# A change to a kernel

A Trainium2 kernel in raw Bass. Each change is traced through the code before it is run; then its result is given, and at the end why.

## The inputs

From the reference program:

~~~python
D_MODEL = 1024
BATCH = 1
SEQ = 512
DEPTH = 1
DEC_BATCH = 8
DEC_SEQ = 4
PAST_LEN = 4096
PAGE_SIZE = 128
RWKV_HEADS = 8
RWKV_HEAD_DIM = 64
RWKV_WIDTH = RWKV_HEADS * RWKV_HEAD_DIM
LORA_W = 64
LORA_A = 64
LORA_V = 32
LORA_G = 128
RWKV_SPLITS = (RWKV_WIDTH, 2 * RWKV_WIDTH, 3 * RWKV_WIDTH, 3 * RWKV_WIDTH + LORA_W, 3 * RWKV_WIDTH + LORA_W + LORA_A)
RWKV_COLS = 3 * RWKV_WIDTH + LORA_W + LORA_A + LORA_G
GN_EPS = RWKV_HEAD_DIM * 1e-5
CONV_WIDTH = 31
CONV_CH = 512
CONV_BUF = CONV_WIDTH - 1
N_MEM = 256
MEM_HEADS = 4
MEM_HEAD_DIM = 128
MEM_WIDTH = MEM_HEADS * MEM_HEAD_DIM
N_BRANCH = 3
OFF_GLU = RWKV_COLS
OFF_Q = OFF_GLU + 2 * CONV_CH
OFF_GATE = OFF_Q + MEM_WIDTH
IN_COLS = OFF_GATE + N_BRANCH * D_MODEL
N_EXPERTS = 128
TOP_K = 8
D_EXPERT = 256
D_SHARED = 256
ROUTED_SCALE = 2.5
MOE_BLOCK = 64
LN_EPS = 1e-5
ALPHA = (2 * DEPTH) ** 0.25
BETA = (8 * DEPTH) ** -0.25
kernel_name = 'rwkv7_conformer_memattn_moe_deepnorm_step'
~~~

The reference program's inputs, by name, type and shape:

~~~text
x_prompt: float32 [1, 512, 1024]
x_sample: float32 [8, 4, 1024]
state_wkv: float32 [1, 8, 8, 64, 64]
state_shift: float32 [1, 8, 1024]
state_conv: float32 [1, 8, 30, 512]
cache_mem_k: float32 [1, 8, 256, 4, 128]
cache_mem_v: float32 [1, 8, 256, 4, 128]
mem_prompt: float32 [1, 256, 1024]
w_in: float32 [1, 1024, 6400]
w_in_vmix: float32 [0, 1024, 32]
mu_shift: float32 [1, 1792]
mu_vmix: float32 [0, 32]
w0: float32 [1, 512]
w_up: float32 [1, 64, 512]
a0: float32 [1, 512]
a_up: float32 [1, 64, 512]
v0: float32 [0, 512]
v_up: float32 [0, 32, 512]
g_up: float32 [1, 128, 512]
k_k: float32 [1, 512]
k_a: float32 [1, 512]
r_k: float32 [1, 8, 64]
lnx_g: float32 [1, 512]
lnx_b: float32 [1, 512]
w_o_a: float32 [1, 512, 1024]
conv_w: float32 [1, 31, 512]
conv_b: float32 [1, 512]
cn_g: float32 [1, 512]
cn_b: float32 [1, 512]
w_o_b: float32 [1, 512, 1024]
w_mem_kv: float32 [1, 1024, 1024]
w_o_c: float32 [1, 512, 1024]
w_out: float32 [1, 1024, 1024]
ln1_g: float32 [1, 1024]
ln1_b: float32 [1, 1024]
ln2_g: float32 [1, 1024]
ln2_b: float32 [1, 1024]
w_router: float32 [1, 1024, 128]
b_router: float32 [1, 128]
w_e1: float32 [1, 128, 1024, 256]
w_e3: float32 [1, 128, 1024, 256]
w_e2: float32 [1, 128, 256, 1024]
w_s1: float32 [1, 1024, 256]
w_s3: float32 [1, 1024, 256]
w_s2: float32 [1, 256, 1024]
~~~

## The kernel

This version passes the check below. Parts that the changes do not touch are left out, as marked.

~~~python
from contextlib import ExitStack
import concourse.bass as bass
from concourse import mybir
F32 = mybir.dt.float32
U32 = mybir.dt.uint32
I32 = mybir.dt.int32
ALU = mybir.AluOpType
ACT = mybir.ActivationFunctionType
AX = mybir.AxisListType
ds = bass.ds
P = 128
D = 1024
KD = D // P
SEQ, BS, TS = 512, 8, 4
SB = TS + 1
NS = BS * SB
NT = SEQ + NS
# ... lines 18 to 20 left out
HD = 64
CH = 64
# ... lines 23 to 41 left out
NTT = len(TILES)
# ... lines 43 to 67 left out
class Memory:
    def __init__(self, nc, ctx):
        self.nc, self.ctx, self.sems = nc, ctx, {}
        self.arena = self.sb("arena", [P, ARENA])
# ... lines 72 to 86 left out
        self.ps = [ctx.enter_context(nc.psum_tensor(f"bank{i}", [P, 512], F32)) for i in range(8)]
# ... lines 88 to 101 left out
    def at(self, offset, *shape):
# ... lines 103 to 106 left out
        v = self.arena[:, offset:offset + n]
# ... lines 108 to 116 left out
def stage_load(nc, m, io):
# ... lines 118 to 141 left out
    with nc.Block() as block:
# ... lines 143 to 168 left out
        def _(pool):
            pool.memset(m.ident[:], 1.0)
            pool.drain()
            pool.affine_select(out=m.ident[:], in_=m.ident[:], compare_op=ALU.is_equal, fill=0.0, base=0,
# ... lines 173 to 190 left out
            pool.affine_select(out=m.fold[0:HD, :], in_=m.fold[0:HD, :], compare_op=ALU.is_equal, fill=0.0, base=0,
                               pattern=[[-1, HD]], channel_multiplier=1)
            pool.affine_select(out=m.fold[HD:P, :], in_=m.fold[HD:P, :], compare_op=ALU.is_equal, fill=0.0, base=0,
                               pattern=[[-1, HD]], channel_multiplier=1)
            pool.drain()
            pool.affine_select(out=m.upper[:, 0, :], in_=m.upper[:, 0, :], compare_op=ALU.is_gt, fill=0.0, base=0,
                               pattern=[[1, P]], channel_multiplier=-1)
            pool.affine_select(out=m.upper[:, 1, :], in_=m.upper[:, 1, :], compare_op=ALU.is_ge, fill=0.0, base=0,
                               pattern=[[1, P]], channel_multiplier=-1)
            pool.affine_select(out=m.lower[:], in_=m.lower[:], compare_op=ALU.is_gt, fill=0.0, base=0,
                               pattern=[[-1, P]], channel_multiplier=1)
            pool.iota(m.slot[:], pattern=[[0, 2], [1, SLOTS]], base=0, channel_multiplier=0, allow_small_or_imprecise_dtypes=True)
            pool.iota(m.row[:], pattern=[[P, NTT]], base=0, channel_multiplier=1, allow_small_or_imprecise_dtypes=True)
            pool.drain()
            pool.affine_select(out=m.valid[:], in_=m.valid[:], compare_op=ALU.is_gt, fill=0.0, base=NS,
                               pattern=[[0, 1]], channel_multiplier=-1)
            pool.drain()
            for j in range(KW):
                for h in range(2):
                    cols = spread[:, h * HD:(h + 1) * HD]
                    pool.affine_select(out=cols, in_=cols, compare_op=ALU.not_equal, fill=1.0, base=-32 * j - 16 * h,
                                       pattern=[[0, HD]], channel_multiplier=1)
                pool.drain()
            for b in range(BS):
                pool.affine_select(out=m.valid[:], in_=m.valid[:], compare_op=ALU.not_equal, fill=0.0, base=-SB * b,
                                   pattern=[[0, 1]], channel_multiplier=1)
                pool.drain()
            pool.sem_inc(s_const, 1)
# ... lines 219 to 302 left out
def piece(q, first, every, count):
    i, rest = divmod(q - first, every)
    return i if rest == 0 and 0 <= i < count else None
def stage_front(nc, m, io):
# ... lines 307 to 327 left out
    up, down, before = m.at(O_UP, KW, SEQ), m.at(O_DOWN, KW, SEQ), cum
# ... lines 329 to 347 left out
    with nc.Block() as block:
# ... lines 349 to 438 left out
        def _(pe):
# ... lines 440 to 578 left out
            def prepare(q):
                for g, (at, bank) in enumerate(LORA_AT):
                    if at == q:
# ... lines 582 to 585 left out
                        if bank == 2:
# ... lines 587 to 593 left out
                        for h, (a, b) in enumerate(halves):
                            mm = pe.matmul(m.ps[bank + h][:, 0:HALF], w_wa[r, j * P:(j + 1) * P], proj[r, T_WA, 1 + a:1 + b],
# ... lines 596 to 605 left out
                for j, (at, bank) in enumerate(OUTGATE_AT):
                    if at == q:
# ... lines 608 to 614 left out
                        for h, (a, b) in enumerate(halves):
                            mm = pe.matmul(m.ps[bank + h][:, 0:HALF], w_g[:, j * P:(j + 1) * P], proj[:, T_G, 1 + a:1 + b],
                                           start=True, stop=True)
                        mm.then_inc(s_g, 1)
                for j, (at, bank) in enumerate(SPREAD_AT):
                    if at == q:
# ... lines 621 to 629 left out
                        for h, (a, b) in enumerate(halves):
                            mm = pe.matmul(m.ps[bank + h][:, 0:HALF], spread[32 * j:32 * j + 32, :],
                                           norm[32 * j:32 * j + 32, a:b], start=True, stop=True)
                        mm.then_inc(s_back, 1)
                for j, (at, bank) in enumerate(BONUS_AT):
                    if at == q:
# ... lines 636 to 640 left out
                        for h, (a, b) in enumerate(halves):
                            mm = pe.matmul(m.ps[bank + h][:, 0:HALF], m.heads[:, :], terms[j % 2][:, a:b], start=True, stop=True)
# ... lines 643 to 664 left out
        def _(act):
            act.sem_inc(s_free, 2)
            def copy_tiles(first, tile, count, func):
                with act.Fori(0, count // 2) as i:
                    for u in range(2):
                        act.wait_ge(s_mm, 2 * i + first + u + 1)
                        act.activation(proj[:, ds(2 * i + tile + u, 1), 1:1 + HALF], m.ps[2 * u][:, 0:HALF], func)
                        act.activation(proj[:, ds(2 * i + tile + u, 1), 1 + HALF:PW], m.ps[2 * u + 1][:, 0:HALF], func)\
                           .then_inc(s_ev, 1)
                        act.wait_ge(s_ev, 2 * i + first + u + 1)
                        act.sem_inc(s_free, 1)
# ... lines 676 to 743 left out
            def prepare(q):
# ... lines 745 to 749 left out
                for g, (at, bank) in enumerate(LORA_AT):
                    if at == q:
                        j, out, vec = g // 2, (rate, agate)[g % 2], (V_W0, V_A0)[g % 2]
                        act.wait_ge(s_lora, g + 1)
                        for h, (a, b) in enumerate(halves):
                            last = act.activation(out[:, j, a:b], m.ps[bank + h][:, 0:HALF], ACT.Sigmoid,
                                                  bias=m.vec[:, vec + j:vec + j + 1])
                        last.then_inc(s_lc, 1)
                for j, (at, bank) in enumerate(OUTGATE_AT):
                    if at == q:
                        act.wait_ge(s_g, j + 1)
                        for h, (a, b) in enumerate(halves):
                            last = act.activation(outg[:, j, a:b], m.ps[bank + h][:, 0:HALF], ACT.Copy)
# ... lines 763 to 799 left out
        def _(dve):
# ... lines 801 to 822 left out
            for j in range(KW):
                cols = sample_cols(conv[:, j, SEQ:NT])
                dve.tensor_scalar(cols, cols, m.vec[:, V_CB + j:V_CB + j + 1], None, ALU.add)
# ... lines 826 to 876 left out
            def spread_product(j, bank):
                dve.wait_ge(s_back, j + 1)
                for h, (a, b) in enumerate(halves):
                    last = dve.tensor_tensor(kkey[:, j, a:b], m.ps[bank + h][:, 0:HALF], kkey[:, j, a:b], ALU.mult)
# ... lines 881 to 888 left out
            def prepare(q):
# ... lines 890 to 920 left out
                for j, (at, bank) in enumerate(SPREAD_AT):
                    if at == q:
                        spread_product(j, bank)
# ... lines 924 to 960 left out
def wkv_programs(m, io):
# ... lines 962 to 965 left out
    up, down, before = m.at(O_UP, KW, SEQ), m.at(O_DOWN, KW, SEQ), m.at(O_BEFORE, KW, NT)
# ... lines 967 to 981 left out
    LEVELS = 6
# ... lines 983 to 987 left out
    s_u, s_un, s_sa, s_sac = sem("rhs_done"), sem("rhs_copied"), sem("sa_done"), sem("sa_copied")
# ... lines 989 to 1016 left out
    def gpsimd(pool):
# ... lines 1018 to 1057 left out
        for t in range(TS):
            sample_step(t)
            pool.drain()
            pool.sem_inc(sem("sample_steps_done"), 1)
# ... lines 1062 to 1074 left out
    def tensor(pe):
# ... lines 1076 to 1079 left out
        def chunk(n, u):
# ... lines 1081 to 1090 left out
            for lv in range(LEVELS):
                for p in range(KW):
# ... lines 1093 to 1103 left out
                    cols = 128 if lv < LEVELS - 2 else 64
                    last = product(out[:, 0:cols], g[:, 2, :], g[:, 0:2].rearrange("p q t -> p (q t)")[:, 0:cols],
# ... lines 1106 to 1112 left out
            for p in range(KW):
                pe.wait_ge(s_r, 20 * n + KW * (LEVELS - 2) + p + 1)
                pe.wait_ge(s_un, 4 * n + p + 1)
                product(a(p)[:, 64:128], grown[LEVELS % 2][:, p, 0, :], rhs[:, p, :], start=True, stop=True).then_inc(s_sa, 1)
# ... lines 1117 to 1130 left out
    def scalar(act):
        def values(n, u):
            act.activation(vvec[u], val[:, :, ds(n * CH, CH)], ACT.Copy).then_inc(s_v, 1)
        def chunk(n, u, more):
            if more:
                values(n + 1, 1 - u)
            for lv in range(LEVELS - 1):
                for p in range(KW):
                    act.wait_ge(s_sq, 24 * n + KW * lv + p + 1)
                    first = 1 if lv < LEVELS - 2 else 2
                    act.activation(grown[(lv + 1) % 2][:, p, first:3].rearrange("p q t -> p (q t)"),
                                   level_bank(p, lv)[:, first * HD:3 * HD], ACT.Copy).then_inc(s_na, 1)
# ... lines 1143 to 1145 left out
            for p in range(KW):
                act.wait_ge(s_sa, 4 * n + p + 1)
                act.activation(sa[:, p, :], a(p)[:, 64:128], ACT.Copy).then_inc(s_sac, 1)
            for p in range(KW):
                act.wait_ge(s_y, 4 * n + p + 1)
                act.activation(yout[:, p, ds(n * CH, CH)], b(p)[:, 0:64], ACT.Copy).then_inc(s_yc, 1)
        act.sem_inc(s_yc, 4)
# ... lines 1153 to 1159 left out
    def vector(dve):
        def vectors(n, u):
            cols = ds(n * CH, CH)
            dve.tensor_tensor(qri[u][:, :, 0, :], kkey[:, :, cols], before[:, :, cols], ALU.mult)
            dve.tensor_tensor(bvec[u], bkey[:, :, cols], up[:, :, cols], ALU.mult)
            dve.tensor_tensor(qri[u][:, :, 1, :], rec[:, :, cols], down[:, :, cols], ALU.mult)
            dve.tensor_tensor(kvec[u], key[:, :, cols], up[:, :, cols], ALU.mult).then_inc(s_bd, 1)
        def chunk(n, u, more):
# ... lines 1168 to 1185 left out
            for p in range(KW):
                dve.tensor_scalar(sdec[:, p, :], state[:, p, :], down[:, p, ds(n * CH + CH - 1, 1)], None, ALU.mult)
            dve.drain()
            for p in range(KW):
                dve.wait_ge(s_st, 4 * n + p + 1)
                dve.wait_ge(s_sa, 4 * n + p + 1)
                dve.scalar_tensor_tensor(out=state[:, p, :], in0=a(p)[:, 128:192],
                                         scalar=down[:, p, ds(n * CH + CH - 1, 1)],
# ... lines 1194 to 1196 left out
        dve.sem_inc(s_sd, 4)
# ... lines 1198 to 1205 left out
O_MERGED = O_KKEY
assert O_MERGED + KD * NT <= O_EXT
def load_w13(sp, m, io, e, buf, sem):
    w = m.at(O_WEXP[buf], 3, 2 * D)
    for x, name in enumerate(("w_e1", "w_e3")):
        src = io[name][0][ds(e, 1)].rearrange("e (p c) n -> p (e c n)", c=KD)
        sp.dma_start(w[:, x, :], src).then_inc(sem, 16)
def load_w2(sp, m, io, e, buf, sem):
    w = m.at(O_WEXP[buf], 3, 2 * D)
    src = io["w_e2"][0][ds(e, 1)].rearrange("e (p c) n -> p (e c n)", c=2)
# ... lines 1216 to 1219 left out
def merge_programs(m, io):
# ... lines 1221 to 1238 left out
    I = KD // 2
# ... lines 1240 to 1243 left out
    def sync(sp):
        def load(x, u, tile):
            b, name, _ = order[x]
            w_o = io[name][0].rearrange("(k p) n -> p k n", p=P)
            sp.dma_start(gw[u], w_in[:, :, ds(tile * P + OFF_GATE + b * D, P)]).then_inc(sem(f"branch_weights_{u}"), 16)
            sp.dma_start(ow[u], w_o[:, :, ds(tile * P, P)]).then_inc(sem(f"branch_weights_{u}"), 16)
# ... lines 1250 to 1345 left out
    def scalar(act):
# ... lines 1347 to 1375 left out
        for j in range(KW):
            last = act.activation(conv[:, j, :], conv[:, j, :], ACT.Silu, scale=m.vec[:, V_CG + j:V_CG + j + 1],
# ... lines 1378 to 1392 left out
    def vector(dve):
        def step(x, i, u):
            s = 8 * x + 2 * i + u
            dst = merged[:, ds(2 * i + u, 1), :].rearrange("p a n -> p (a n)")
# ... lines 1397 to 1403 left out
            dve.sem_inc(s_free, 1)
# ... lines 1405 to 1410 left out
        def finish(j, cols):
            dve.tensor_scalar(yv[:, j, cols], yv[:, j, cols], m.vec[:, V_LG + j:V_LG + j + 1], m.vec[:, V_LB + j:V_LB + j + 1],
                              ALU.mult, ALU.add)
            dve.drain()
            dve.tensor_tensor(yv[:, j, cols], yv[:, j, cols], bonus[:, j, cols], ALU.add)
            dve.drain()
            dve.tensor_tensor(yv[:, j, cols], yv[:, j, cols], outg[:, j, cols], ALU.mult)
            dve.drain()
        y_p, means_p, ysq_p = yv[:, :, 0:SEQ], means[:, :, 0:SEQ], ysq[:, :, 0:SEQ]
        dve.sem_inc(s_free, 2)
# ... lines 1421 to 1470 left out
        dve.sem_inc(sem("rwkv_ready"), 1)
# ... lines 1472 to 1489 left out
O_HT = O_MERGED + KD * NT
O_INFO = O_HT + KD * NT
O_LN = O_INFO + NTT * NEP * 3
assert O_PLACE + NTT * NEP <= O_MERGED and O_LN + 2 * D <= O_TOP
O_SACT = O_MERGED
O_SSAM = O_SACT + 2 * NT
O_SSIL = O_SSAM + 2 * BS * TS
THIRD = NT // 3
O_REST = O_PLACE + NTT * NEP
O_PICK = O_REST + NTT * NE
assert O_PICK + 3 * NE <= O_MERGED
O_SMALLS = O_LN + 2 * D
assert O_SMALLS + 8 * NTT + 32 <= O_TOP
O_OH = O_TOP + 2 * WEXP
O_GATES = O_OH + 2 * NTT * P
assert O_GATES + 4 <= ARENA
O_XG = 2 * WEXP
O_XTE = O_XG + 2 * D
assert O_XTE + 2 * KD * P <= O_WS[0]
O_YG = O_SSIL + 2 * THIRD
O_HE = O_YG + 2 * D
O_SE = O_HE + DE
O_HTE = O_SE + DE
assert O_HTE + DE <= O_HT
O_RES = O_XTE + 2 * KD * P
O_W2S = O_RES + NTT * D
O_ALPHA = O_W2S + 2 * D
O_FOLD32 = O_ALPHA + P
assert O_FOLD32 + BS * TS <= O_PLACE
O_HSAM = O_SSIL
assert O_HSAM + KD * BS * TS <= O_YG
O_CSTAT, O_CJUNK = O_PLACE, O_INFO
PART = 2 * D
O_LOW = ((O_HT, O_HT + PART), (O_WEXP[0], O_WEXP[0] + PART), (O_WEXP[1], O_WEXP[1] + PART),
         (O_WEXP[0] + 2 * PART, O_WEXP[1] + 2 * PART))
O_HIGH = ((O_WEXP[2], O_WEXP[2] + PART), (O_WEXP[3], O_WEXP[3] + PART), (O_WEXP[2] + 2 * PART, O_WEXP[3] + 2 * PART), (O_XG, O_XTE))
O_SPART = O_W2S
assert O_HT + 2 * PART <= O_INFO
RES_ROWS = [P] * (NTT - 1) + [BS * TS]
LAST = (0, 1, 2, NTT - 1, 3)
# ... lines 1530 to 1536 stand in the diff
    lnp, junk, wr = m.at(O_LN, 2, D), m.at(O_JUNK, D), m.at(O_WR, KD, NE)
    ws = [m.at(o, KD, DE) for o in O_WS]
    sact, ssil = m.at(O_SACT, 2, NT), m.at(O_SSIL, 2, THIRD)
    ssam = m.at(O_SSAM, 2, BS * TS)
    stats, score = m.at(O_MSTAT, NTT, 8), m.at(O_SCORE, NTT, NE)
    place, info, bias = m.at(O_PLACE, NTT, NEP), m.at(O_INFO, NTT, NEP, 3), m.at(O_BR, NE)
    picked, counts, rest = m.at(O_OH, NTT, NE), m.at(O_OH + NTT * NE, NTT, NE), m.at(O_REST, NTT, NE)
    sel, rank, gated = (m.at(O_PICK + x * NE, NE) for x in range(3))
    top8, small = m.at(O_SMALLS, NTT, 8), m.at(O_SMALLS + 8 * NTT, 32)
    xg, yg = m.at(O_XG, 2, D), m.at(O_YG, 2, D)
    xt, onehot = m.at(O_XTE, 2, KD, P), m.at(O_OH, 2, NTT, 2, SLOTS)
    hid, sil, hidT, gates = m.at(O_HE, DE), m.at(O_SE, DE), m.at(O_HTE, 2, P), m.at(O_GATES, 4)
    weights = [m.at(o, 3, 2 * D) for o in O_WEXP]
    w13 = [w[:, 0:2, :].rearrange("p x (c n) -> p x c n", c=KD) for w in weights]
    w2 = [w[:, 2, :].rearrange("p (c n) -> p c n", c=2) for w in weights]
    sem = m.sem
    s_pick, s_pos = sem("experts_picked"), sem("queue_places")
    s_z, s_mean, s_sq = sem("z_product"), sem("z_mean"), sem("z_squares")
    s_var, s_dev, s_h = sem("z_variance"), sem("z_deviation"), sem("h_rows_ready")
    s_ht0, s_hc0, s_rt, s_rc = sem("h_turned"), sem("h_turned_copied"), sem("router_done"), sem("router_copied")
    s_sh, s_ss, s_sa = sem("shared_hidden"), sem("shared_silu"), sem("shared_act")
    s_oh, s_slot, s_idx = sem("one_hot_ready"), sem("slots_found"), sem("slot_indices_ready")
    s_in = [sem(f"rows_gathered_{v}") for v in range(2)]
    s_out = [sem(f"rows_scattered_{v}") for v in range(2)]
    s_t, s_xt = sem("pair_rows_turned"), sem("pair_rows_copied")
    s_gu, s_sil, s_hid = sem("pair_products"), sem("pair_silu"), sem("pair_hidden")
    s_ht, s_hc, s_y = sem("hidden_turned"), sem("hidden_copied"), sem("pair_output")
    s_yv, s_ya = sem("output_scaled_vector"), sem("output_scaled_scalar")
    s_w13 = [sem(f"expert_w13_{v}") for v in range(2)]
    s_w2 = [sem(f"expert_w2_{v}") for v in range(2)]
    s_rounds = sem("rounds_known")
    res, w2s, spart = m.at(O_RES, NTT, D), m.at(O_W2S, 2, D), m.at(O_SPART, PART)
    alpha, fold32, hsam = m.at(O_ALPHA, P), m.at(O_FOLD32, BS * TS), m.at(O_HSAM, KD, BS * TS)
    fstats, fjunk = m.at(O_CSTAT, NTT, 8), m.at(O_CJUNK, D)
    s_bp, s_base = sem("base_product"), sem("base_copied")
# ... lines 1572 to 1575 left out
    S = SLOTS
# ... lines 1577 to 1586 left out
    def sync(sp):
# ... lines 1588 to 1592 left out
                sp.wait_ge(s_z, NTT)
                for e in (0, 1):
                    prefetch_expert(sp, m, io, e)
            sp.wait_ge(s_h, i + 1)
            sp.dma_start(io["h_rows"][c0:c0 + n, :], z[0:n, i % 2, :]).then_inc(sem(f"h_rows_out_{i % 2}"), 16)
        for x, name in enumerate(("ln2_g", "ln2_b")):
            sp.dma_start(lnp[:, x, :], io[name][0:1, :].to_broadcast([P, D])).then_inc(sem("ln2_loaded"), 16)
        sp.wait_ge(s_oh, 1)
        sp.dma_start(w2s, io["w_s2"][0].rearrange("(k p) n -> p k n", p=P)).then_inc(sem("shared_down_loaded"), 16)
        count = rounds(sp)
        def load(r, done, v, e):
            sp.wait_ge(s_gu, NP * r + done + 1)
            for t in range(2):
                load_w13(sp, m, io, e + t, 2 * v + t, s_w13[v])
            sp.wait_ge(s_y, NP * r + done + 1)
            for t in range(2):
                load_w2(sp, m, io, e + t, 2 * v + t, s_w2[v])
        with sp.Fori(0, count) as r:
            with sp.Fori(0, NP // 2 - 1) as i:
                for v in range(2):
                    load(r, 2 * i + v, v, 4 * i + 4 + 2 * v)
            with sp.If(r < count - 1):
                for v in range(2):
                    load(r, NP - 2 + v, v, 2 * v)
        routed = io["routed_rows"].rearrange("(t k) d -> t k d", k=TOPK)
        def ranks(i, place, first, s):
            for a in range(2):
                t0 = TILES[i][0] + a * HD
                sp.dma_start(m.arena[:, place[i][a]:place[i][a] + PART],
                             routed[t0:t0 + HD, first:first + 4, :].rearrange("t (x k) d -> x t (k d)", x=2)).then_inc(s[i], 16)
        def low(i):
# ... lines 1624 to 1630 stand in the diff
        low(1)
        low(2)
        sp.wait_ge(s_out[0], (16 * NP // 2) * count + 16)
        low(3)
        sp.wait_ge(s_out[1], (16 * NP // 2) * count + 16)
        for i in range(3):
            high(i)
        sp.wait_ge(s_xt, NP * count + 1)
        sp.dma_start(spart, io["routed_rows"][SEQ * TOPK:NT * TOPK].rearrange("(b y k) d -> b y (k d)", b=BS, k=2)[:, 4:4 * SB])              .then_inc(sem("sample_ranks_loaded"), 16)
        sp.wait_ge(s_in[1], (16 * NP // 2) * count + 16)
        high(3)
        for g, i in enumerate(LAST):
            c0, n = TILES[i]
            sp.wait_ge(s_y_out, g + 1)
            if i < NTT - 1:
                sp.dma_start(io["out_y_p"][0, c0:c0 + n, :], res[:, i, :]).then_inc(sem("outputs_written"), 16)
            else:
                sp.dma_start(io["out_y_s"].rearrange("b t d -> (b t) d"), res[0:BS * TS, i, :])\
                  .then_inc(sem("outputs_written"), 16)
        sp.wait_ge(sem("outputs_written"), 16 * OUT_ALL)
    def gpsimd(pool):
        pool.memset(score[:, NTT - 1, :], 1.0).then_inc(sem("score_zeroed"), 1)
        for x, name in enumerate(("ln1_g", "ln1_b")):
            pool.dma_start(lnp[:, x, :], io[name][0:1, :].to_broadcast([P, D]))\
                .then_inc(sem("ln1_loaded"), 16)
        pool.wait_ge(sem("tile_merged"), KD)
        for i, (c0, n) in enumerate(TILES):
            if i >= 2:
                pool.wait_ge(s_mean, i - 1)
            if i < NTT - 1:
                pool.dma_start(xr[:, i % 2, :], io["x_prompt"][0, c0:c0 + n, :]).then_inc(sem(f"x_again_{i}"), 16)
# ... lines 1662 to 1673 left out
        def gather(g, v, w):
            pool.wait_ge(s_idx, g + 2)
            pool.wait_ge(s_t, g + 1)
            pool.sem_inc(sem("gathers_begun"), 1)
# ... lines 1678 to 1680 left out
        pool.sem_inc(s_t, 2)
# ... lines 1682 to 1684 left out
        with pool.Fori(0, count) as r:
            with pool.Fori(0, NP // 4) as i:
                for u in range(4):
# ... lines 1688 to 1691 left out
                    pool.sem_inc(sem("scatters_begun"), 1)
                    pool.indirect_dma_start(io["routed_rows"][:, :],
                                            bass.IndirectOffsetOnAxis(ap=m.index[:, u, 1:2], axis=0),
                                            yg[:, u % 2, :], None,
                                            bounds_check=NT * TOPK - 1, oob_is_err=False).then_inc(s_out[u % 2], 16)
    def tensor(pe):
        def product(i, ks):
            c0, n = TILES[i]
            if i >= 2 and ks[0] == 0:
                pe.wait_ge(s_mean, i - 1)
            for k in ks:
                if i == 0:
                    pe.wait_ge(sem("tile_merged"), k + 1)
                for h in range(2):
                    mm = pe.matmul(z_bank(i, h), merged[:, k, c0:c0 + n], wout[:, k, h * 512:(h + 1) * 512],
                                   start=(k == 0), stop=(k == KD - 1))
            if ks[-1] == KD - 1:
                mm.then_inc(s_z, 1)
        def turn_h(i):
            c0, n = TILES[i]
            pe.wait_ge(s_h, i + 1)
            if i >= 1:
                pe.wait_ge(s_hc0, i)
            for k in range(KD):
                mm = pe.transpose(m.ps[4 + k // 4][:, (k % 4) * n:(k % 4 + 1) * n], z[0:n, i % 2, k * P:(k + 1) * P],
                                  m.ident[0:n, 0:n])
            mm.then_inc(s_ht0, 1)
        def route(i):
            c0, n = TILES[i]
            pe.wait_ge(s_hc0, i + 1)
            if i >= 2:
                pe.wait_ge(s_rc, i - 1)
# ... lines 1724 to 1743 stand in the diff
            for j in range(2):
                pe.matmul(bank, sact[:, j, cols] if n == P else ssam[:, j, :], w2s[:, j, h * 512:(h + 1) * 512],
                          start=(j == 0), stop=False)
            for k in range(4):
                mm = pe.matmul(bank[:, k * P:(k + 1) * P], hT[:, 4 * h + k, cols] if n == P else hsam[:, 4 * h + k, :], alpha,
                               start=False, stop=(k == 3))
            mm.then_inc(s_bp, 1)
        def fold(i, place, s):
            high = place is O_HIGH
            pe.wait_ge(s[i], 32)
            for h in range(2):
                for k in range(2):
                    for a in range(2):
                        part = m.at(place[i][a], PART)
                        mm = pe.matmul(final_bank(i, h)[a * HD:(a + 1) * HD, :], m.fold[:, :],
                                       part[:, k * D + h * 512:k * D + (h + 1) * 512],
                                       start=(not high and k == 0), stop=(high and k == 1))
            if high:
                mm.then_inc(s_all, 1)
        def find_slots(g, n, v):
            pe.wait_ge(s_oh, g + 1)
            pe.wait_ge(s_idx, g + 1)
            for i in range(NTT):
                mm = pe.matmul(p_slot[:, 0:6], onehot[:, v, i].rearrange("p e s -> p (e s)"),
                               info[:, i, ds(2 * n, 2), :].rearrange("p e x -> p (e x)"), start=(i == 0), stop=(i == NTT - 1))
            mm.then_inc(s_slot, 1)
        def turn(v):
            for c in range(KD):
                mm = pe.transpose(p_turn[c // 4][:, (c % 4) * P:(c % 4 + 1) * P], xg[:, v, c::KD], m.ident[:, :])
            mm.then_inc(s_t, 1)
        first, second = range(KD // 2), range(KD // 2, KD)
        pe.wait_ge(sem("w_out_loaded"), 32)
        product(0, range(KD))
        product(1, range(KD))
        turn_h(0)
        pe.wait_ge(sem("router_loaded"), 16)
        for i in range(2, NTT):
            product(i, first)
            route(i - 2)
            product(i, second)
            turn_h(i - 1)
        route(NTT - 2)
        pe.wait_ge(sem("shared_loaded"), 32)
        pe.wait_ge(s_mean, NTT - 1)
        shared(0, 0)
        turn_h(NTT - 1)
        route(NTT - 1)
        shared(1, 0)
        pe.wait_ge(s_hc0, NTT)
        pe.wait_ge(s_pick, 4)
        pe.matmul(m.ps[4][:, :], m.upper[:, 0, :], picked[:, 0:4, :].rearrange("p a n -> p (a n)"), start=True, stop=False)
        pe.matmul(m.ps[4][:, :], m.ones[:, :], counts[:, 0:4, :].rearrange("p a n -> p (a n)"), start=False, stop=True)\
          .then_inc(s_pos, 1)
        pe.wait_ge(s_pick, NTT)
        pe.matmul(m.ps[5][:, 0:NE], m.upper[:, 0, :], picked[:, 4, :], start=True, stop=False)
        pe.matmul(m.ps[5][:, 0:NE], m.ones[:, :], counts[:, 4, :], start=False, stop=True)
        pe.matmul(m.ps[5][:, NE:2 * NE], m.ones[:, :], counts[:, 4, :], start=True, stop=False)
        pe.matmul(m.ps[5][:, NE:2 * NE], m.ones[:, :], picked[:, 4, :], start=False, stop=True).then_inc(s_pos, 1)
        pe.wait_ge(s_mean, NTT)
        pe.wait_ge(s_rc, NTT - 1)
        shared(0, 1)
# ... lines 1805 to 1816 stand in the diff
                    n = 2 * i + v
                    pe.wait_ge(s_w13[v], (64 * NP // 2) * r + 64 * i + 64)
                    pe.wait_ge(s_xt, NP * r + n + 1)
                    for c in range(KD):
                        for t in range(2):
                            mm = pe.matmul(p_gu[t * S:(t + 1) * S, :], xt[:, v, c, t * S:(t + 1) * S],
                                           w13[2 * v + t][:, :, c, :], start=(c == 0), stop=(c == KD - 1))
                    mm.then_inc(s_gu, 1)
                    pe.wait_ge(s_in[1 - v], (16 * NP // 2) * r + 16 * i + 16 * v + 16)
                    turn(1 - v)
                    pe.wait_ge(s_hid, NP * r + n + 1)
                    for j in range(2):
                        mm = pe.transpose(p_ht[:, j * P:(j + 1) * P], hid[:, j::2], m.ident[:, :])
                    mm.then_inc(s_ht, 1)
                    find_slots(NP * r + n + AHEAD, n + AHEAD, v)
                    pe.wait_ge(s_w2[v], (32 * NP // 2) * r + 32 * i + 32)
                    pe.wait_ge(s_hc, NP * r + n + 1)
                    pe.wait_ge(s_yv, NP * r + n + 1)
                    pe.wait_ge(s_ya, NP * r + n + 1)
                    for j in range(2):
                        for h in range(2):
                            for t in range(2):
# ... lines 1839 to 1857 stand in the diff
        pe.wait_ge(s_hc, NP * count)
        pe.wait_ge(s_yv, NP * count + 1)
        pe.wait_ge(s_ya, NP * count + 1)
        for i in range(NTT - 1):
            fold(i, O_LOW, s_low)
        for i in range(3):
            fold(i, O_HIGH, s_high)
        pe.wait_ge(s_fmean, 1)
        pe.wait_ge(sem("sample_ranks_loaded"), 16)
        for h in range(2):
            for k in range(2):
                mm = pe.matmul(final_bank(NTT - 1, h)[0:BS * TS, :], fold32,
                               spart[:, k * D + h * 512:k * D + (h + 1) * 512], start=(k == 0), stop=(k == 1))
        mm.then_inc(s_all, 1)
        fold(3, O_HIGH, s_high)
    def scalar(act):
        def square(i):
            n = TILES[i][1]
            act.wait_ge(s_mean, i + 1)
            act.activation(junk[0:n, :], z[0:n, i % 2, :], ACT.Square, bias=stats[0:n, i, 3:4], accum_out=stats[0:n, i, 4:5])\
               .then_inc(s_sq, 1)
        def root(i):
            n = TILES[i][1]
            act.wait_ge(s_var, i + 1)
            act.activation(stats[0:n, i, 6:7], stats[0:n, i, 5:6], ACT.Sqrt).then_inc(s_dev, 1)
        def copy_h(i):
            c0, n = TILES[i]
            act.wait_ge(s_ht0, i + 1)
            for g in range(2):
                last = act.activation(hT[:, 4 * g:4 * g + 4, c0:c0 + n],
                                      m.ps[4 + g][:, 0:4 * n].rearrange("p (k n) -> p k n", k=4), ACT.Copy)
            last.then_inc(s_hc0, 1)
        def scores(i):
            n = TILES[i][1]
            act.wait_ge(s_rt, i + 1)
            act.activation(score[0:n, i, :], m.ps[6 + i % 2][0:n, 0:NE], ACT.Sigmoid).then_inc(s_rc, 1)
        def copy_turned(g, v):
            act.wait_ge(s_t, g + 3)
            for x in range(2):
                last = act.activation(xt[:, v, 4 * x:4 * x + 4, :], p_turn[x][:, :].rearrange("p (c s) -> p c s", c=4), ACT.Copy)
            last.then_inc(s_xt, 1)
        for i in range(NTT):
            if i >= 2:
                scores(i - 2)
            if i >= 1:
                copy_h(i - 1)
            square(i)
            root(i)
        scores(NTT - 2)
        copy_h(NTT - 1)
# ... lines 1908 to 1918 stand in the diff
                for u in range(4):
                    n = 4 * i + u
                    act.wait_ge(s_gu, NP * r + n + 1)
                    act.activation(sil, p_gu[:, 0:DE], ACT.Silu).then_inc(s_sil, 1)
                    copy_turned(NP * r + n + 1, 1 - u % 2)
                    act.wait_ge(s_y, NP * r + n + 1)
# ... lines 1925 to 1940 stand in the diff
            act.activation(fjunk[0:n, :], res[0:n, i, :], ACT.Square, bias=st[:, 3:4], accum_out=st[:, 4:5]).then_inc(s_fsq, 1)
            act.wait_ge(s_fvar, g + 1)
            act.activation(st[:, 6:7], st[:, 5:6], ACT.Sqrt).then_inc(s_fdev, 1)
    def vector(dve):
        slot5 = m.slot[:, 0:S].rearrange("p (a e s) -> p a e s", a=1, e=1).to_broadcast([P, NTT, 2, S])
        def one_hot(n, v):
            at = place[:, :, ds(2 * n, 2)].rearrange("p a (e o) -> p a e o", o=1).to_broadcast([P, NTT, 2, S])
            dve.tensor_tensor(onehot[:, v], slot5, at, ALU.is_equal).then_inc(s_oh, 1)
        def slots_out(g, w):
            dve.wait_ge(s_slot, g + 1)
            for t in range(2):
                rows = slice(t * S, (t + 1) * S)
                dve.tensor_copy(gates[rows, w:w + 1], p_slot[rows, 3 * t + 2:3 * t + 3])
                last = dve.tensor_scalar(m.index[rows, w, :], p_slot[rows, 3 * t:3 * t + 2], FAR, None, ALU.add)
# ... lines 1955 to 1961 stand in the diff
        def mean(i):
            n = TILES[i][1]
            x, zi, st = xr[0:n, i % 2, :], z[0:n, i % 2, :], stats[0:n, i, :]
            dve.wait_ge(s_z, i + 1)
            dve.wait_ge(sem(f"x_again_{i}"), 16 if i < NTT - 1 else 16 * (1 + TS))
            if i >= 2:
                dve.wait_ge(sem(f"h_rows_out_{i % 2}"), 16 * (i // 2))
                dve.wait_ge(s_ht0, i - 1)
            for h in range(2):
                cols = slice(h * 512, (h + 1) * 512)
                dve.scalar_tensor_tensor(out=zi[:, cols], in0=x[:, cols], scalar=ALPHA, in1=z_bank(i, h),
                                         op0=ALU.mult, op1=ALU.add, accum_out=st[:, h:h + 1])
            dve.drain()
            dve.tensor_tensor(st[:, 2:3], st[:, 0:1], st[:, 1:2], ALU.add)
            dve.drain()
            dve.tensor_scalar(st[:, 3:4], st[:, 2:3], -1.0 / D, None, ALU.mult).then_inc(s_mean, 1)
        def norm(i):
            n = TILES[i][1]
            zi, st = z[0:n, i % 2, :], stats[0:n, i, :]
            dve.wait_ge(s_sq, i + 1)
            dve.tensor_scalar(st[:, 5:6], st[:, 4:5], 1.0 / D, LN_EPS, ALU.mult, ALU.add).then_inc(s_var, 1)
            dve.scalar_tensor_tensor(out=zi, in0=zi, scalar=st[:, 3:4], in1=lnp[0:n, 0, :], op0=ALU.add, op1=ALU.mult)
            dve.wait_ge(s_dev, i + 1)
            dve.reciprocal(st[:, 7:8], st[:, 6:7])
            dve.drain()
            dve.scalar_tensor_tensor(out=zi, in0=zi, scalar=st[:, 7:8], in1=lnp[0:n, 1, :], op0=ALU.mult, op1=ALU.add)\
               .then_inc(s_h, 1)
        def pick(i):
            dve.wait_ge(s_rc, i + 1)
            dve.tensor_tensor(sel, score[:, i, :], bias, ALU.add)
            dve.drain()
# ... lines 1993 to 2024 left out
        for i in range(NTT):
            if i >= 2:
                pick(i - 2)
            mean(i)
            if i >= 2:
                weigh(i - 2)
            norm(i)
        dve.sem_inc(s_yv, 1)
        dve.sem_inc(s_idx, 1)
        pick(NTT - 2)
        weigh(NTT - 2)
        pick(NTT - 1)
        weigh(NTT - 1)
        dve.wait_ge(s_pos, 1)
        dve.tensor_tensor(place[:, 0:4, 0:NE], m.ps[4][:, :].rearrange("p (a n) -> p a n", a=4), rest[:, 0:4, :], ALU.add)
        dve.wait_ge(s_pos, 2)
        dve.tensor_tensor(place[:, 4, 0:NE], m.ps[5][:, 0:NE], rest[:, 4, :], ALU.add)
        dve.drain()
        one_hot(0, 0)
        dve.tensor_copy(info[:, :, NE:NEP, :], info[:, :, 0:NEP - NE, :])
        one_hot(1, 1)
        slots_out(0, 0)
        most, more = small[:, 24:25], small[:, 25:26]
        dve.tensor_reduce(most, m.ps[5][:, NE:2 * NE], AX.X, ALU.max)
        dve.tensor_scalar(place[:, :, NE:NEP], place[:, :, 0:NEP - NE], -float(S), None, ALU.add)
        dve.drain()
        dve.tensor_scalar(top8[:, 0, 0:MAX_ROUNDS - 1], m.slot[:, 1:MAX_ROUNDS], float(SLOTS), most, ALU.mult, ALU.is_lt)
        dve.drain()
        dve.tensor_reduce(more, top8[:, 0, 0:MAX_ROUNDS - 1], AX.X, ALU.add)
        dve.drain()
        dve.tensor_scalar(m.rounds[:, :], more, 1.0, None, ALU.add).then_inc(s_rounds, 1)
# ... lines 2056 to 2068 stand in the diff
        with dve.Fori(0, count) as r:
            with dve.Fori(0, NP // 4) as i:
                for u in range(4):
                    n = 4 * i + u
                    one_hot(n + AHEAD, u % 2)
                    dve.wait_ge(s_sil, NP * r + n + 1)
                    dve.tensor_tensor(hid, p_gu[:, DE:2 * DE], sil, ALU.mult).then_inc(s_hid, 1)
                    dve.wait_ge(s_ht, NP * r + n + 1)
                    dve.tensor_copy(hidT.rearrange("p j s -> p (j s)"), p_ht[:, 0:2 * P]).then_inc(s_hc, 1)
                    dve.wait_ge(s_out[u % 2], (16 * NP // 2) * r + 32 * i + 16 * (u // 2) + 16)
                    slots_out(NP * r + n + AHEAD, (u + AHEAD) % 4)
# ... lines 2080 to 2102 stand in the diff
                dve.wait_ge(s_in[v], (16 * NP // 2) * r + 16 * NP // 2 + 16)
            dve.tensor_scalar(place, place, -float(S), None, ALU.add)
            dve.drain()
        def final_mean(g, i):
            n, st, zi = RES_ROWS[i], fstats[0:RES_ROWS[i], i, :], res[0:RES_ROWS[i], i, :]
            dve.wait_ge(s_all, g + 1)
            for h in range(2):
                cols = slice(h * 512, (h + 1) * 512)
                dve.scalar_tensor_tensor(out=zi[:, cols], in0=zi[:, cols], scalar=1.0, in1=final_bank(i, h)[0:n, :],
                                         op0=ALU.mult, op1=ALU.add, accum_out=st[:, h:h + 1])
            dve.drain()
            dve.tensor_tensor(st[:, 2:3], st[:, 0:1], st[:, 1:2], ALU.add)
            dve.drain()
            dve.tensor_scalar(st[:, 3:4], st[:, 2:3], -1.0 / D, None, ALU.mult).then_inc(s_fmean, 1)
        def final_norm(g, i):
            n, st, zi = RES_ROWS[i], fstats[0:RES_ROWS[i], i, :], res[0:RES_ROWS[i], i, :]
            dve.wait_ge(s_fsq, g + 1)
            dve.tensor_scalar(st[:, 5:6], st[:, 4:5], 1.0 / D, LN_EPS, ALU.mult, ALU.add).then_inc(s_fvar, 1)
            dve.scalar_tensor_tensor(out=zi, in0=zi, scalar=st[:, 3:4], in1=lnp[0:n, 0, :], op0=ALU.add, op1=ALU.mult)
            dve.wait_ge(s_fdev, g + 1)
            dve.reciprocal(st[:, 7:8], st[:, 6:7])
            dve.drain()
            dve.scalar_tensor_tensor(out=zi, in0=zi, scalar=st[:, 7:8], in1=lnp[0:n, 1, :], op0=ALU.mult, op1=ALU.add)\
               .then_inc(s_y_out, 1)
        dve.wait_ge(sem("ln2_loaded"), 32)
        for g, i in enumerate(LAST):
            final_mean(g, i)
            final_norm(g, i)
    return sync, gpsimd, tensor, scalar, vector
def stage_wkv_to_experts(nc, m, io):
    wkv_sync, wkv_gpsimd, wkv_tensor, wkv_scalar, wkv_vector = wkv_programs(m, io)
# ... lines 2134 to 2217 left out
~~~

## The check

Each version is built for the chip and then run in the instruction-level simulator with its race detector on. The run must end, and the outputs must be finite and agree with the reference within bounds. A version can fail by a data race, a semaphore race, a deadlock, NaN or inf, wrong values, a read of memory that it has not written, or a refusal by the build. The simulator fills memory that was never written with NaN and refuses most reads of bytes that still belong to an earlier tile.

## Change 1, to the kernel above

~~~diff
--- before.py
+++ after.py
@@ -1530,7 +1530,7 @@
 ABSENT = 4096.0
 MAX_ROUNDS = (BS * TS + SEQ + SLOTS - 1) // SLOTS
 NP = NE // 2
-EARLY_GROUPS = ((0, 0, 3), (0, 1, 7))
+EARLY_GROUPS = ((0, 0, 3), (0, 1, 7), (0, 2, 6))
 def mix_programs(m, io):
     merged, hT = m.at(O_MERGED, KD, NT), m.at(O_HT, KD, NT)
     wout, xr, z = m.at(O_WOUT, KD, D), m.at(O_XROWS, 2, D), m.at(O_LNZ, 2, D)
@@ -1624,7 +1624,7 @@
             ranks(i, O_LOW, 0, s_low)
         def high(i):
             ranks(i, O_HIGH, 4, s_high)
-        sp.wait_ge(s_base, 2 * NTT + 13)
+        sp.wait_ge(s_base, 2 * NTT + 17)
         sp.wait_ge(s_out[1], (16 * NP // 2) * count)
         low(0)
         sp.wait_ge(s_xt, NP * count)
@@ -1724,20 +1724,20 @@
             for k in range(KD):
                 mm = pe.matmul(m.ps[6 + i % 2][0:n, 0:NE], hT[:, k, c0:c0 + n], wr[:, k, :], start=(k == 0), stop=(k == KD - 1))
             mm.then_inc(s_rt, 1)
-        def shared_half(x, j, first, bank):
+        def shared_half(x, j, first, base, bank):
             for k in range(KD):
                 mm = pe.matmul(m.ps[bank][:, x * THIRD:(x + 1) * THIRD], ws[x][:, k, j * P:(j + 1) * P],
-                               m.arena[:, ds(first + O_HT + k * NT, THIRD)], start=(k == 0), stop=(k == KD - 1))
+                               m.arena[:, ds(first + (base + k * NT), THIRD)], start=(k == 0), stop=(k == KD - 1))
             return mm
         def shared(x, g):
             j, third, bank = EARLY_GROUPS[g]
-            mm = shared_half(x, j, third * THIRD, bank)
+            mm = shared_half(x, j, third * THIRD, O_HT, bank)
             if x == 1:
-                mm.then_inc(s_sh, 1)
-        def shared_late(j, first, done):
-            pe.wait_ge(s_sa, done)
-            shared_half(0, j, first, 7)
-            shared_half(1, j, first, 7).then_inc(s_sh, 1)
+                mm.then_inc(s_sh, 1 + g // 2)
+        def shared_late(i):
+            pe.wait_ge(s_sa, i + 3)
+            shared_half(0, 1, i * THIRD, O_HT - 4 * THIRD, 7)
+            shared_half(1, 1, i * THIRD, O_HT - 4 * THIRD, 7).then_inc(s_sh, 1)
         def base(t, h):
             n, cols = RES_ROWS[t], slice(t * P, (t + 1) * P)
             bank = m.ps[7][0:n, :]
@@ -1805,12 +1805,15 @@
         find_slots(0, 0, 0)
         shared(1, 1)
         find_slots(1, 1, 1)
+        pe.wait_ge(s_rc, NTT)
+        shared(0, 2)
+        shared(1, 2)
         count = rounds(pe)
         pe.wait_ge(s_in[0], 16)
         turn(0)
         pe.wait_ge(s_sa, 1)
         pe.wait_ge(sem("shared_down_loaded"), 16)
-        pe.sem_inc(s_bp, 12)
+        pe.sem_inc(s_bp, 16)
         with pe.Fori(0, count) as r:
             with pe.Fori(0, NP // 2) as i:
                 for v in range(2):
@@ -1839,19 +1842,16 @@
                                 mm = pe.matmul(p_y[h][t * S:(t + 1) * S, :], hidT[:, j, t * S:(t + 1) * S],
                                                w2[2 * v + t][:, j, h * 512:(h + 1) * 512], start=(j == 0), stop=(j == 1))
                     mm.then_inc(s_y, 1)
-                    with pe.If((NP // 2) * r + i < 11):
+                    with pe.If((NP // 2) * r + i < 13):
                         if v == 0:
-                            with pe.If(i < 3):
-                                shared_late(1, i * THIRD, i + 2)
-                        else:
-                            with pe.If(i < 4):
-                                with pe.If(i > 2):
-                                    shared_late(0, 2 * THIRD, 5)
-                        with pe.If(i > 5):
+                            with pe.If(i < 7):
+                                with pe.If(i > 3):
+                                    shared_late(i)
+                        with pe.If(i > 7):
                             pe.wait_ge(s_base, 2 * i + (v + 1))
                             for t in range(NTT):
-                                with pe.If(i < 7 + t):
-                                    with pe.If(i > 5 + t):
+                                with pe.If(i < 9 + t):
+                                    with pe.If(i > 7 + t):
                                         base(t, v)
         pe.wait_ge(s_idx, NP * count + 3)
         pe.wait_ge(s_xt, NP * count + 1)
@@ -1908,11 +1908,13 @@
         scores(NTT - 1)
         def shared_gate(g, bank):
             act.wait_ge(s_sh, g + 1)
-            act.activation(ssil[:, g % 2, :], m.ps[bank][:, 0:THIRD], ACT.Silu).then_inc(s_ss, 1)
+            act.activation(ssil[:, g % 2, :], m.ps[bank][:, 0:THIRD], ACT.Silu).then_inc(s_ss, 1 + g // 2)
         shared_gate(0, 3)
         act.sem_inc(s_ya, 1)
         copy_turned(0, 0)
         shared_gate(1, 7)
+        act.wait_ge(s_sa, 1)
+        shared_gate(2, 6)
         count = rounds(act)
         with act.Fori(0, count) as r:
             with act.Fori(0, NP // 4) as i:
@@ -1925,16 +1927,15 @@
                     act.wait_ge(s_out[u % 2], (16 * NP // 2) * r + 32 * i + 16 * (u // 2) + 16)
                     act.activation(yg[:, u % 2, 512:D], p_y[1][:, :], ACT.Copy, scale=gates[:, u:u + 1]).then_inc(s_ya, 1)
                     if u == 0:
-                        with act.If((NP // 4) * r + i < 2):
-                            act.wait_ge(s_sh, 2 * i + 3)
-                            act.activation(ssil[:, 0, :], m.ps[7][:, 0:THIRD], ACT.Silu).then_inc(s_ss, 1)
+                        with act.If((NP // 4) * r + i < 4):
+                            with act.If(i > 1):
+                                act.wait_ge(s_sh, 2 * i + 1)
+                                act.activation(ssil[:, 1, :], m.ps[7][:, 0:THIRD], ACT.Silu).then_inc(s_ss, 1)
                     if u == 2:
-                        with act.If((NP // 4) * r + i < 1):
-                            shared_gate(3, 7)
-                    if u == 3:
-                        with act.If((NP // 4) * r + i < 2):
-                            with act.If(i > 0):
-                                shared_gate(5, 7)
+                        with act.If((NP // 4) * r + i < 3):
+                            with act.If(i > 1):
+                                act.wait_ge(s_sh, 6)
+                                act.activation(ssil[:, 0, :], m.ps[7][:, 0:THIRD], ACT.Silu).then_inc(s_ss, 1)
         for g, i in enumerate(LAST):
             n, st = RES_ROWS[i], fstats[0:RES_ROWS[i], i, :]
             act.wait_ge(s_fmean, g + 1)
@@ -1955,7 +1956,8 @@
             last.then_inc(s_idx, 1)
         def shared_product(g, j, cols, bank):
             dve.wait_ge(s_ss, g + 1)
-            dve.tensor_tensor(sact[:, j, cols], m.ps[bank][:, THIRD:2 * THIRD], ssil[:, g % 2, :], ALU.mult).then_inc(s_sa, 1)
+            dve.tensor_tensor(sact[:, j, cols], m.ps[bank][:, THIRD:2 * THIRD], ssil[:, g % 2, :], ALU.mult)\
+               .then_inc(s_sa, 5 if g == 2 else 1)
         def third(x):
             return slice(x * THIRD, (x + 1) * THIRD)
         den, scale, rows8 = small[:, 0:NTT], small[:, 8:8 + NTT], small[:, 16:16 + NTT]
@@ -2056,13 +2058,14 @@
         slots_out(1, 1)
         shared_product(0, 0, third(0), 3)
         shared_product(1, 0, third(1), 7)
+        shared_product(2, 0, third(2), 6)
         def shared_samples():
             dve.drain()
             for j in range(2):
                 dve.tensor_copy(ssam[:, j, :].rearrange("p (b t) -> p b t", b=BS), sample_cols(sact[:, j, SEQ:NT]))
             for k in range(KD):
                 last = dve.tensor_copy(hsam[:, k, :].rearrange("p (b t) -> p b t", b=BS), sample_cols(hT[:, k, SEQ:NT]))
-            last.then_inc(s_base, 13)
+            last.then_inc(s_base, 17)
         dve.tensor_scalar(alpha, m.ident[:, :], ALPHA, None, ALU.mult)
         dve.tensor_reduce(fold32, m.ident[:, :].rearrange("p (n x) -> p n x", x=4), AX.X, ALU.add)
         count = rounds(dve)
@@ -2080,23 +2083,24 @@
                     dve.wait_ge(s_y, NP * r + n + 1)
                     dve.tensor_scalar(yg[:, u % 2, 0:512], p_y[0][:, :], gates[:, u:u + 1], None, ALU.mult)\
                        .then_inc(s_yv, 1)
-                    with dve.If((NP // 4) * r + i < (6 if u < 2 else 5)):
+                    with dve.If((NP // 4) * r + i < (7 if u < 2 else 6)):
                         if u == 0:
-                            with dve.If(i < 2):
-                                dve.wait_ge(s_ss, 2 * i + 3)
-                                dve.tensor_tensor(m.arena[:, ds(2 * THIRD * i + O_SACT + NT, THIRD)], m.ps[7][:, THIRD:2 * THIRD],
-                                                  ssil[:, 0, :], ALU.mult).then_inc(s_sa, 1)
+                            with dve.If(i < 4):
+                                with dve.If(i > 1):
+                                    dve.wait_ge(s_ss, 2 * i + 1)
+                                    dve.tensor_tensor(m.arena[:, ds(2 * THIRD * i + (O_SACT + NT - 4 * THIRD), THIRD)],
+                                                      m.ps[7][:, THIRD:2 * THIRD], ssil[:, 1, :], ALU.mult).then_inc(s_sa, 1)
+                                with dve.If(i > 2):
+                                    shared_samples()
                         if u == 2:
-                            with dve.If(i < 1):
-                                shared_product(3, 1, third(1), 7)
-                        if u == 3:
-                            with dve.If(i < 2):
-                                with dve.If(i > 0):
-                                    shared_product(5, 0, third(2), 7)
-                                    shared_samples()
-                        with dve.If(i > 2):
+                            with dve.If(i < 3):
+                                with dve.If(i > 1):
+                                    dve.wait_ge(s_ss, 6)
+                                    dve.tensor_tensor(sact[:, 1, third(1)], m.ps[7][:, THIRD:2 * THIRD], ssil[:, 0, :], ALU.mult)\
+                                       .then_inc(s_sa, 1)
+                        with dve.If(i > 3):
                             dve.wait_ge(s_bp, 4 * i + (u + 1))
-                            dve.tensor_copy(m.arena[:, ds(2 * D * i + (O_RES - 6 * D + 512 * u), 512)], m.ps[7][:, :])\
+                            dve.tensor_copy(m.arena[:, ds(2 * D * i + (O_RES - 8 * D + 512 * u), 512)], m.ps[7][:, :])\
                                .then_inc(s_base, 1)
             for v in range(2):
                 dve.wait_ge(s_out[v], (16 * NP // 2) * r + 16 * NP // 2 + 16)
~~~

### Trace

1. The hunks in order.
 - `EARLY_GROUPS` gains `(0, 2, 6)`: j 0, third 2, bank 6.
 - Sync's wait on `s_base` goes from +13 to +17.
 - `shared_half` takes `base`. `shared` raises `s_sh` by `1 + g // 2`. `shared_late(i)` covers j 1 only, in bank 7.
 - Tensor prologue: wait `s_rc` NTT, then two halves of group 2. `s_bp` is seeded with 16.
 - Tensor loop: late groups at i 4..6, base at i 8..12.
 - Scalar: `shared_gate(2, 6)` behind `s_sa` 1, and late gates moved.
 - Vector: `s_sa` increment of 5 for g 2, an early `shared_product(2, ...)`, seed 17, late products at i 2 and 3, copies at i 4..6.

2. Constants: NT = 552, THIRD = 184, NTT = 5, NP = 64. Tensor trip i with v is pair n = 2i+v. Scalar and vector trip i with u is n = 4i+u.

3. Does `s_sh` still match its waits? Groups 0, 1 and 2 add 1, 1 and 2, giving 4. Late groups at tensor i 4, 5, 6 (n 8, 10, 12) make 5, 6, 7. Early gates wait for 1, 2, 3, and the third is met by the jump to 4. Late gates: i 2, u 0 (n 8) waits 5; i 2, u 2 (n 10) waits 6; i 3, u 0 (n 12) waits 2*3+1 = 7. Each matches its own pair.

4. `s_ss`: 1, 2, 4 early, then 5, 6, 7. Vector waits 1, 2, 3, then 5 (n 8), 6 (n 10) and 7 (n 12). These are consistent.

5. `s_sa`: 1, 2, then 2+5 = 7, then 8, 9, 10. `shared_late(i)` waits i+3: 7, 8, 9. Seven cannot be reached without group 2's product, so bank 7's group 1 reader is finished too. Each semaphore has one raising engine, so no wait can be met by an unrelated increment.

6. Can the late chain deadlock? At n 8 the tensor engine runs `shared_late(4)` after `s_y`, needing only prologue products. Scalar reads after `s_sh` 5, vector after `s_ss` 5. At n 10 it needs `s_sa` 8, which vector raises at the end of n 8 without anything from n 10. The n 12 case is the same with 9. No cycle.

7. Addresses. Late moving operand: `ds(first + (base + k * NT), THIRD)` with base `O_HT - 4 * THIRD`. i 4 gives O_HT + 552k, i 5 adds 184, i 6 adds 368. The product destination `2 * THIRD * i + (O_SACT + NT - 4 * THIRD)` gives, at i 2, O_SACT+552; at i 3, O_SACT+552+368. The middle one is `sact[:, 1, third(1)]`. So j 1 is complete, and j 0 is filled by the three prologue products.

8. The `ssil` slots. Groups 0, 1, 2 use 0, 1, 0; late ones use 1, 0, 1. Gate 2 overwrites slot 0 behind `act.wait_ge(s_sa, 1)`, after product 0. The n 8 gate has `s_sh` 5, which follows the tensor wait for `s_sa` 7, so product 1 has read slot 1. `s_sh` 6 follows `s_sa` 8, so product 2 has read slot 0. `s_sh` 7 follows 9, covering slot 1's n 8 reader.

9. `hsam` begins at `O_SSIL` and is 8*32 = 256 words, so it overwrites `ssil`. `shared_samples()` at i 3 comes after the last product, begins with `dve.drain()`, and no later gate writes `ssil`. It also reads `sact[:, j, SEQ:NT]`, which lies in third 2: j 0 was written in the prologue, j 1 just before the drain.

10. Base arithmetic. Tensor seeds `s_bp` with 16; bases at n 16..25 give 17..26. Vector at i 4, u 0 waits 17; at i 6, u 1 waits 26. The limits 7 and 6 give 4+4+2 = 10 copies. `s_base` is 17 after the samples; tensor waits 2*8+0+1 = 17, then 18 for v 1, up to 26 at i 12, v 1. The final value is 27, sync's 2*5+17. Destinations: i 4, u 0 gives `O_RES`; i 6, u 1 gives O_RES+4*1024+512. Tile t sits at i = 8+t.

11. Does keeping `ws` alive to n 12 collide with `res`? `O_RES` is the end of `xt`, bounded by `O_WS[0]`, so an overlap is possible. The first `res` copy waits `s_bp` 17, raised by a tensor matmul at n 16, after all late matmuls in program order. The Trainium skill's TensorE page says matmuls complete in program order. Closed. `hT` is overwritten by `low(0)` only after `s_base` 27.

12. Bank 7 between late groups and base: base first waits `s_base` 17, which follows the last product's read.

13. Bank 6 in the prologue. Its earlier user is `route(4)`, `m.ps[6 + i % 2]`, read by `scores(4)`. The new `pe.wait_ge(s_rc, NTT)` closes that; scores(4) needs only `s_rt` 5, already issued. `hT` is complete behind `s_hc0` NTT. The second half's start flag clears bits of the whole bank, but the first half is then complete, so its data stays.

14. Who writes bank 6 next? The `p_*` bank assignments are left out. The only prologue wait after group 2 is `s_sa` 1, which does not cover product 2. If bank 6 holds `p_ht` or `p_y`, the first write waits for `s_hid` or `s_hc`, which vector raises after product 2, and that closes it. If it held `p_turn` or `p_gu`, there would be an unordered write; if `p_slot`, `slots_out(1, 1)` could collide with the halves. Printed hints: `pe.wait_ge(s_sa, 1)` guards bank 3 ahead of the loop's first write, `p_gu`; `turn(0)` follows the rounds value, after the last read of bank 5. Nothing printed puts an unguarded writer on bank 6.

15. Prologue waiting order. Scalar: gate 0, `copy_turned(0, 0)`, gate 1, then `s_sa` 1. `copy_turned` needs `turn(0)`, which needs rows gathered from `slots_out`, which vector issues before its products. Tensor issues group 2 before `turn(0)` without waiting on scalar beyond `s_rc`. No cycle.

16. Later rounds. Tensor's outer test `(NP // 2) * r + i < 13`, scalar's `(NP // 4) * r + i` and vector's are false for r of 1 or more, so nothing repeats. The lowest computed address, `O_RES - 8 * D` at i 0, is 16384-8192, not negative.

17. Weighing: every counter, address and slot agrees. The riskiest new access is product 2's read of bank 6 against its next writer; the order through `s_hid` closes it for the likely tenants, with the assignment unprinted. The forecast is a pass, with a data race on bank 6 as the remaining risk.

Verdict before the run: it passes the check (chance of passing: 80 in 100).

### Result

The version passed the check. It also gave the right result on a Trainium2 chip.

## Why change 1 passed

A near version failed with a data race:

~~~text
RaceCondition: Single-core race (core 0)
WRITE(arena) without proper synchronization with prior op READ(arena) which is DVE instruction #911, but this WRITE is only synchronized with DVE instructions through #906.
Prior Instruction I-8666 : DVE TensorTensor wait:S[shared_silu]>=1 out=[dt.float32@arena_set+25418:[[51976, 128], [1, 184]]] in=[dt.float32@bank3_set+184:[[512, 128], [1, 184]], dt.float32@arena_set+26586:[[51976, 128], [1, 184]]] op=AluOpType.mult  update:S[shared_act]++1
[cut]
~~~

From that version to this one:

~~~diff
--- before.py
+++ after.py
@@ -1914,4 +1914,5 @@
         copy_turned(0, 0)
         shared_gate(1, 7)
+        act.wait_ge(s_sa, 1)
         shared_gate(2, 6)
         count = rounds(act)
~~~

Gate 2 is where this change could most easily break. The newly early `shared_gate(2, 6)` writes `ssil[:, g % 2, :]`, slot 0, and product 0 reads that same slot on the vector engine.

The `s_sh` wait inside the gate does not order them. The tensor engine issues group 2 before its own `pe.wait_ge(s_sa, 1)`, so reaching the third `s_sh` count says nothing about product 0. The line that orders them is scalar's `act.wait_ge(s_sa, 1)`, which only `shared_product(0, 0, third(0), 3)` can satisfy first. The PSUM page supplies the rule that an increment attached to an engine instruction fires on its completion, so the read is over.

The near version lacks only that wait. Its message names the reader: DVE instruction #911, waiting `S[shared_silu]>=1`, reading `bank3_set+184` and `arena_set+26586`, and raising `S[shared_act]++1`; this is product 0. The unordered write is synchronized with DVE only through #906. The message's end is cut, but the one added wait stands directly before gate 2, whose activation is the next write of slot 0, and later writes of that slot already follow `s_sa` 7 or more, so the writer is gate 2's activation.

Later reuse needs no extra scalar wait: `s_sh` 5, 6 and 7 come from `shared_late`, which first waits `s_sa` 7, 8 and 9.

The trace in hindsight. Step 8 decided it: it puts gate 2's overwrite of slot 0 "behind `act.wait_ge(s_sa, 1)`, after product 0", exactly what the near version lacks. Step 17 ranked bank 6 as riskier, while the near run failed in `ssil`.

Step 14 is false in "The only prologue wait after group 2 is `s_sa` 1": `pe.wait_ge(s_in[0], 16)` and `pe.wait_ge(sem("shared_down_loaded"), 16)` also follow. Neither is shown to cover product 2.

Step 14's bank tenants are a guess, and what `rounds(pe)` waits for is left out. Step 16's 16384 needs the unprinted value of `WEXP`. The pass settles the bank 6 doubt for the simulated run, and the chip run gave the right result; the tenants stay unprinted.

To carry over. When a product moves ahead and reuses a two-slot buffer, check that the new writer waits for the old reader's completion, itself or through a producer that waited for it; a wait on its own producer's count does not cover that if the producer ran without the reader.
